# A change to a kernel

A Trainium2 kernel in raw Bass. Each change is traced through the code before it is run; then its result is given, and at the end why.

## The inputs

From the reference program:

~~~python
D_MODEL = 2048
BATCH = 1
SEQ = 256
DEPTH = 1
HEAD_DIM = 64
Q_BLOCK = 128
RMS_EPS = 1e-6
MASK_VALUE = -1e30
ALIBI_MAX_EXP = 8.0
FOX_HEADS = 7
NSA_HEADS = 8
NSA_KV_GROUPS = 2
NSA_CMP_LEN = 32
NSA_CMP_STRIDE = 16
NSA_SEL_BLOCK = 64
NSA_TOP_N = 16
NSA_WINDOW = 512
NSA_FORCE_SCORE = 1e4
DIL_CONFIGS = ((128, 1), (512, 4), (2048, 16))
DIL_HEADS_PER_GROUP = 3
DIL_HEADS = DIL_HEADS_PER_GROUP * len(DIL_CONFIGS)
DIFF_HEADS = 4
DIFF_QK_DIM = 64
DIFF_V_DIM = 2 * DIFF_QK_DIM
MIX_WIDTH = (FOX_HEADS + NSA_HEADS + DIL_HEADS) * HEAD_DIM + DIFF_HEADS * DIFF_V_DIM
D_FF = ((8 * D_MODEL + 3 * 256 - 1) // (3 * 256)) * 256
NSA_KV = NSA_KV_GROUPS * HEAD_DIM
N_IN = sum(w for _, w in IN_SPLITS)
CHUNK = 64
N_MEM = 256
NORM_EPS = 1e-6
NEG_INF = -1e30
A_HEADS = 8
A_HEAD_DIM = 128
A_WIDTH = A_HEADS * A_HEAD_DIM
A_LEFT_CHUNKS = 8
A_BAND = (A_LEFT_CHUNKS + 1) * CHUNK
REL_CLIP = 128
B_HEADS = 16
B_HEAD_DIM = 64
B_WIDTH = B_HEADS * B_HEAD_DIM
DECAY_LORA = 64
def setup_inputs(seed=0):
    out = dict(first_inputs(seed))
    for name, value in second_inputs(seed + 1).items():
        if name != "x":
            out[name + "_2"] = value
    return out
def setup_inputs(seed=0):
    import zlib
    import numpy as np
    out = dict(_drawn_inputs(seed))
    spreads = {}
    factors = {'norm_mix_g': 8.0,
     'norm_ffn_g': 7.757,
     'fox_f_bias': 3.138,
     'nsa_cmp_pos': 6.67,
     'diff_lambda': 3.861,
     'diff_subln_g': 8.0,
     'a_q_g_2': 8.0,
     'a_k_g_2': 8.0,
     'b_mu_w_2': 64.0,
     'b_k_k_2': 64.0,
     'b_k_a_2': 11.862,
     'b_ln_b_2': 22.434,
     'mem_norm_g_2': 8.0,
     'c_q_g_2': 8.0,
     'c_k_g_2': 8.0,
     'a_rel_bias_2': 8.0,
     'b_w2_2': 5.679,
     'b_ln_w_2': 4.788}
    for name, (base, spread) in spreads.items():
        noise = np.random.default_rng([zlib.crc32(name.encode()), seed]).standard_normal(out[name].shape)
        drawn = base * np.exp(spread * noise) if base else spread * noise
        out[name] = jnp.asarray(drawn.astype(out[name].dtype))
    for name, factor in factors.items():
        out[name] = (out[name] * factor).astype(out[name].dtype)
    return out
~~~

## The kernel

This version passes the check below. Parts that the changes do not touch are left out, as marked.

~~~python
import concourse.bass as bass
from concourse import mybir
from contextlib import ExitStack
import numpy as np
P = 128
SEQ = 256
TT = SEQ // P
D = 2048
KT = D // P
DH = 64
FOX, NSA, DIL, DIFF = 7, 8, 9, 4
N_CMP = 15
# ... lines 13 to 15 left out
CH = 512
# ... lines 17 to 26 left out
PLAN = {}
def plan_loads():
    at = 0
# ... lines 30 to 38 left out
    at = 0
# ... lines 40 to 52 left out
PAIRS = ([("fd", t, FD_Q + t, FD_K + t) for t in range(8)] + [("slc", t, NSA_Q + t, SLCK) for t in range(4)]
# ... lines 54 to 66 left out
N_FILL, N_PRE, PRE_MM = 30, 160, 12
# ... lines 68 to 92 left out
def unit_of(load, q=0):
    if load >= N_BLOCK1:
        g = END1 + 4 * (load - N_BLOCK1) + q
# ... lines 96 to 116 stand in the diff
            for k in range(q, b):
                at_mm[u, k] = i
# ... lines 119 to 122 left out
    high = {at: [] for at in order}
    low = {at: [] for at in order}
    ahead = [unit_of(FILL), unit_of(FILL) + 1]
    for v in range(unit_of(FILL) + 2, end + 2):
        i = at_mm[v - 2, PER_UNIT - 1]
        first, first_low = (at_mm[v, 0], at_mm[v, 8]) if v < end else (len(order) - 1, len(order) - 1)
# ... lines 129 to 169 left out
    for k, (i, q, of) in enumerate(HOSTED_UNITS):
# ... lines 171 to 228 left out
def w_in_columns():
# ... lines 230 to 232 left out
    at, r = 0, {}
# ... lines 234 to 237 left out
    order = [r["fox_q"], r["dil_q"], r["nsa_q"].reshape(8, 64)[pair].ravel(), r["diff_q"],
# ... lines 239 to 241 left out
    order = np.concatenate(order)
# ... lines 243 to 251 left out
    def __init__(self, engine, semaphore, start=0):
        self.engine, self.semaphore, self.n = engine, semaphore, start
# ... lines 254 to 257 left out
    def wait(self):
        self.engine.wait_ge(self.semaphore, self.n)
def hybrid_blocks(nc, A, out):
    ctx = ExitStack()
    with ctx:
# ... lines 263 to 275 left out
        psum = ctx.enter_context(nc.psum_tensor("psum", [P, 8, CH], F32))
# ... lines 277 to 289 left out
        ident, ones, tri = const("ident"), const("ones"), const("tri")
# ... lines 291 to 300 left out
        at = 12288 + N_TAB * TAB_W
# ... lines 302 to 350 left out
        sums = small(2 * NPAIR * TT).rearrange("p (m i) -> p m i", m=TT)
# ... lines 352 to 368 left out
        ada_tmp = sb("ada_tmp", CH)
# ... lines 370 to 376 left out
        S = {n: sem(n) for n in (
            "x_in", "vec_in", "const_in", "mem_unit0", "mem_unit1", "mem_unit2", "mem_unit3", "mem_done", "mem_in1", "acc_free",
            "dve_step", "act_step", "ada_step", "ada_sum", "mod_ready",
            "c_exp", "stat_ready", "root_ready", "norm_ready", "tr_ready", "tr_free",
            "tabs_in0", "tabs_in1", "w1_in", "ada_in0", "ada_in1", "ada_in2", "ada_in3", "early_used", "mem_saved", "piece_used", "gate_exp", "gate_done", "f_abs", "f_ln", "logf_ready",
            "crow_sum", "crow_ready",
# ... lines 383 to 394 left out
        s_ = S
# ... lines 396 to 408 left out
        def tokens(at, n=W3):
# ... lines 410 to 413 left out
        y_a, y_c, y_b = tokens(0), tokens(TT * W3), tokens(2 * TT * W3)
# ... lines 415 to 430 left out
        row_slot = [arena[:, R0 + 10240 + s * W3:R0 + 10240 + (s + 1) * W3] for s in range(5)]
# ... lines 432 to 436 left out
        e_neg = shifted[1]
        lora = ada_tmp[:, 256:512]
# ... lines 439 to 445 stand in the diff
        S_tmp = row_slot[1][:, 704:768]
        b_masks = row_slot[2][:, 0:11 * DH]
        gmask = b_masks[:, 0:4 * DH].rearrange("p (a n) -> p a n", a=4)
        lev = b_masks[:, 4 * DH:10 * DH].rearrange("p (l n) -> p l n", l=6)
# ... lines 450 to 458 stand in the diff
        b_cst = vec[:, 176:176 + 130]
        btri, bind = b_cst[:, 0:P], b_cst[:, P:P + 2]
# ... lines 461 to 484 left out
        ya_hi, ya_lo = (parts(name, at_byte["arena"] + 4 * at, 4, 1024)
                        for name, at in (("ya_high", R0), ("ya_low", R0 + 6144)))
        ya_hi, ya_lo = ([w[:, c, 0:512].rearrange("p (a s) -> p a s", a=2) for c in range(4)] for w in (ya_hi, ya_lo))
# ... lines 488 to 499 left out
        def pool_block2(pool):
            def repeated(dst, name, i=0, n=W3):
                return pool.dma_start(dst, A[name][i:i + 1, 0:n].broadcast_to([P, n]))
            pool.wait_ge(s_["unit_done"], DOWN_U)
            repeated(early_row, "final_g", 0, D).then_inc(s_["row_early"], 16)
# ... lines 505 to 507 left out
            repeated(final_row, "final_g", 0, D).then_inc(s_["final_in"], 16)
# ... lines 509 to 511 left out
            pool.dma_start(ada_tmp[:, 0:256], A["vec2"][:, 512:768]).then_inc(s_["gain_in"], 16)
# ... lines 513 to 517 left out
            pool.dma_start(row_slot[3], A["w2a2"]).then_inc(s_["row_in3"], 16)
            for slot, i in ((4, 3), (0, 0), (1, 1), (2, 2)):
                repeated(row_slot[slot], "b_rows", i).then_inc(s_[f"row_in{slot}"], 16)
# ... lines 521 to 531 left out
            pool.wait_ge(s_["w0_used"], 1)
            repeated(row_slot[4], "b_rows", 4).then_inc(s_["row_in4"], 16)
# ... lines 534 to 540 stand in the diff
            repeated(row_slot[1], "b_rows", 6).then_inc(s_["row_in1"], 16)
            shift(2)
            pool.wait_ge(s_["lerp"], 3)
            for r in CHUNKS:
                pool.dma_start(b_masks[r, 0:10 * DH].rearrange("p (l n) -> p l n", n=DH),
# ... lines 546 to 553 stand in the diff
            def gate_load(b, nb):
                name = "gates_first" if b == 0 and nb < 2 else f"gates_in{b}"
                pool.dma_start(gate_block(b, nb), gates_dram[4 * UPS_ORDER[b] + nb].rearrange("p (m n) -> p m n", m=TT))\
# ... lines 557 to 562 stand in the diff
            for nb in range(2):
                gate_load(0, nb)
# ... lines 565 to 574 left out
            pool.wait_ge(s_["z_used"], 6)
            pool.dma_start(HF, x1_dram).then_inc(s_["x1_back"], 16)
        def act_block2(act, copy, final_squares, rounds, high, split_transposes, woven):
# ... lines 578 to 584 left out
            def read_c_q(i):
                act.wait_ge(s_["unit_done"], unit_of(PLAN["c_q"][0] + i, 3) + 1)
                copy(c_q[:, :, i * CH:(i + 1) * CH], psum[:, 2 * (i % 2):2 * (i % 2) + 2]).then_inc(s_["acc_free"], 1)
# ... lines 588 to 664 left out
            def between(t, step_name):
                for g, half in FILL_HIGH[t, step_name]:
                    half_high(g, half)
                for load, m in FILL_EVICT[t, step_name]:
                    evict(load, m)
# ... lines 670 to 718 left out
            def y_round(hi):
                bank = TRB + rounds[0] % 2
                rounds[0] += 1
                act.wait_ge(s_["tr_ready"], rounds[0])
                copy(hi, psum[:, bank].rearrange("p (k s) -> p k s", k=2)).then_inc(s_["z_split"], 1)
            def read_ux(t):
                act.wait_ge(s_["ux_sum"], t + 1)
                copy(UX.rearrange("p u n -> p (u n)"), psum[:, 7]).then_inc(s_["ux"], 1)
            def read_wz(t):
                act.wait_ge(s_["wz_sum"], t + 1)
                for c in range(2):
# ... lines 730 to 773 stand in the diff
                    split_transposes(4, z_half[0][0], first=4 * (s - 1))
                if s == 2:
# ... lines 776 to 788 left out
        def pe_block2(pe, mm, transposes, unit, split_product, woven, first_load, rounds):
# ... lines 790 to 831 left out
            def between(t, step_name):
                for g, a, b in FILL_PE[t, step_name]:
                    load, q = divmod(g - unit_of(FILL), 4)
                    whi = unit_hi[:, g % 2].rearrange("p (k n) -> p k n", n=CH)
                    wlo = ring_lo[:, g % RING].rearrange("p (k n) -> p k n", n=CH)
                    if a == 0:
                        pe.wait_ge(s_["unit_high"], g + 1)
                    for i in range(a, b):
                        m, part, k = i // 12, i // 4 % 3, i % 4
                        w, x = ((whi, z_hi), (whi, z_lo), (wlo, z_hi))[part]
                        if i == 8:
                            pe.wait_ge(s_["unit_low"], g + 1)
                        j = 2 * load + m
                        if q == 0 and i in (0, 12):
                            if j >= 3:
                                pe.wait_ge(s_["fill_free"], j - 2)
                            elif j == 2:
                                pe.wait_ge(s_["lora_raw"], 1)
                            else:
                                pe.wait_ge(s_["acc_free"], FIRST_ACC["c_q"] + 3)
                        ins = mm(psum[:, FILL_BANKS[j % 3]], x[:, 4 * q + k, m * P:(m + 1) * P], w[:, k],
                                 start=(q == 0 and i in (0, 12)), stop=(q == 3 and i in (11, 23)), skip_group_check=True)
                        if q == 3 and i == 11:
                            ins.then_inc(s_["fill_done"], 1)
                    if b == PER_UNIT:
                        ins.then_inc(s_["unit_done"], 1)
# ... lines 858 to 867 left out
            for p in range(N_PRE):
# ... lines 869 to 903 left out
                if p in (77, 80):
                    a = (77, 80).index(p)
                    if a == 0:
                        pe.wait_ge(s_["pt_ready"], A_UNITS[-1][0] + 1)
                        pe.wait_ge(s_["pv_read"], G0 + A_UNITS[-1][0] + 1)
                        pe.wait_ge(s_["row_in3"], 16)
# ... lines 910 to 918 left out
                if p == 84:
# ... lines 920 to 922 left out
                    for m in range(TT):
                        for t in range(8):
                            mm(psum[:, CB, t * 4 + 2 * m:t * 4 + 2 * m + 2], X1[:, m, t * P:(t + 1) * P], bind,
                               start=True, stop=True)
                    for m in range(TT):
                        for c in range(2):
                            ins = mm(psum[:, SB + 2 * m + c], btri, X1[:, m, c * CH:(c + 1) * CH], start=True, stop=True)
                    ins.then_inc(s_["cum_sum"], 1)
                between("pre", p)
            pe.wait_ge(s_["pre_done"], 1)
            def units(t):
# ... lines 934 to 947 stand in the diff
                    for r in CHUNKS:
                        ins = mm(psum[r, 7, u * P + DH:(u + 1) * P], DD[r, u, 1], b_a[r, m, hc], start=True, stop=True)
                ins.then_inc(s_["ux_sum"], 1)
            def o1_products(t):
                Gs = G2[t % 2]
                pe.wait_ge(s_["ux"], t + 1)
                for u, m, hc in units(t):
                    for r in CHUNKS:
                        mm(psum[r, 7, u * DH:(u + 1) * DH], Gs[r, u, 1], UX[r, u, 0:DH], start=True, stop=False)
# ... lines 957 to 972 stand in the diff
                    for u, r, hc, c2, kr in four_:
                        mm(psum[r, 2 + c2, at:at + DH], UX[kr, u, DH:P], b_b[kr, m, hc], start=True, stop=True)
                    for u, r, hc, c2, kr in four_:
                        mm(psum[r, 2 + c2, at + DH:at + P], b_b[kr, m, hc], UX[kr, u, 0:DH], start=True, stop=False)
                    for u, r, hc, c2, kr in four_:
                        ins = mm(psum[r, 2 + c2, at + DH:at + P], b_k[kr, m, hc], b_v[kr, m, hc], start=False, stop=True)
                ins.then_inc(s_["wz_sum"], 1)
# ... lines 980 to 985 stand in the diff
            def o2_products(t):
# ... lines 987 to 1011 stand in the diff
                            for h2 in range(2):
# ... lines 1013 to 1069 stand in the diff
            pe.wait_ge(s_["fill_free"], 2 * N_FILL - 1)
            def up(s, q):
                hi, lo = yT[s // 4]
                if q == 0:
                    pe.wait_ge(s_["acc_free"], acc + s + 1)
                if s == 1 and q == 0:
                    pe.wait_ge(s_["o2"], 8)
# ... lines 1077 to 1082 left out
            for s in range(12):
                if s in (1, 2):
                    pe.wait_ge(s_["z_used"], 4)
                    transposes(y_c, 4, 4 * (s - 1))
                if s == 7:
                    pe.wait_ge(s_["z_used"], 6)
# ... lines 1089 to 1104 left out
        def dve_block2(dve, step, scale_columns, split_transposes, z_rounds, low, low_half):
# ... lines 1106 to 1171 left out
            def finish(n, qt, t, w, y):
# ... lines 1173 to 1175 left out
                V.tensor_tensor(y[:, qt, 2 * t * w:(2 * t + 2) * w].rearrange("p (j d) -> p j d", j=2),
                                psum[:, OBS[n % 2], 0:2 * w].rearrange("p (j d) -> p j d", j=2),
                                f.unsqueeze(2).broadcast_to([P, 2, w]), ALU.mult).then_inc(s_["pv_read"], 1)
# ... lines 1179 to 1210 left out
            def gate_y(i):
                y = (y_a, y_c)[i // 2][:, :, (i % 2) * CH:(i % 2 + 1) * CH]
                dve.wait_ge(s_["fill_free"], 2 * (F_Z + i + 1))
                V.tensor_tensor(y, y, silu_z[i % 2].rearrange("p (m n) -> p m n", m=TT), ALU.mult).then_inc(s_["z_used"], 1)
# ... lines 1215 to 1221 left out
                    ins.then_inc(s_["unit_low"], 1)
            def between(t, step_name):
# ... lines 1224 to 1230 stand in the diff
            for p in range(N_PRE):
                if p == 0:
# ... lines 1233 to 1278 left out
                if p == 78:
                    dve.wait_ge(s_["lora_out"], 1)
                    dve.wait_ge(s_["row_in4"], 16)
                    V.tensor_tensor(X1, raw, over(row_slot[4]), ALU.add).then_inc(s_["zw_in"], 1)
                    dve.wait_ge(s_["zw_in"], 1)
                    V.tensor_copy(small0[:, 0:1], cst[:, 0:1]).then_inc(s_["w0_used"], 1)
                if p == 81:
                    dve.wait_ge(s_["lora_out"], 2)
                    dve.wait_ge(s_["row_in4"], 32)
# ... lines 1288 to 1325 left out
                if p == 114:
                    step.wait()
                    dve.wait_ge(s_["row_in4"], 48)
                    V.tensor_tensor(X2, X2, over(row_slot[2 + 2]), ALU.mult).then_inc(s_["rk_used"], 1)
                if p == 115:
                    dve.wait_ge(s_["rk_used"], 1)
# ... lines 1332 to 1361 left out
                between("pre", p)
            dve.wait_ge(s_["pre_done"], 1)
            dve.wait_ge(s_["masks_in"], 64)
            twice = ident2.unsqueeze(1).broadcast_to([P, 4, DH])
            def y_round(hi, lo):
                bank = TRB + z_rounds[0] % 2
                z_rounds[0] += 1
                dve.wait_ge(s_["z_split"], z_rounds[0])
                V.tensor_tensor(lo, psum[:, bank].rearrange("p (k s) -> p k s", k=2), hi.bitcast(F32), ALU.subtract)\
                    .then_inc(s_["tr_free"], 1)
# ... lines 1372 to 1382 stand in the diff
                if t:
                    dve.wait_ge(s_["o2_sum"], t)
                V.tensor_scalar(ST[:, 0], WZ[:, 0, 1], c_end[:, t, 0:1], None, ALU.mult).then_inc(s_["state"], 1)
            def next_state(t, c):
                dve.wait_ge(s_["state"], 3 * t + c)
                step(V.tensor_tensor(S_tmp, ST[:, c - 1], WZ[:, c, 1], ALU.add)); step.wait()
                dve.wait_ge(s_["st_sum"], 2 * t + c)
                step(V.tensor_tensor(S_tmp, S_tmp, psum[:, 7, 256 + c * DH:256 + (c + 1) * DH], ALU.add)); step.wait()
                V.tensor_scalar(ST[:, c], S_tmp, c_end[:, t, c:c + 1], None, ALU.mult).then_inc(s_["state"], 1)
            def read_o2(t):
                dve.wait_ge(s_["o2_sum"], t + 1)
                step.wait()
                for h2 in range(2):
                    hc = slice(t * P + h2 * DH, t * P + (h2 + 1) * DH)
                    bank = 2 + h2
                    step(V.tensor_tensor(y_b[DH:P, 0, hc], y_b[DH:P, 0, hc], psum[DH:P, bank, 0:DH], ALU.add))
                    ins = V.tensor_tensor(y_b[:, 1, hc], y_b[:, 1, hc], psum[:, bank, DH:P], ALU.add)
                    if h2 == 0:
                        step(ins)
# ... lines 1402 to 1464 stand in the diff
                return v[:, m].unsqueeze(2).broadcast_to([P, BH, DH])
            square = HF[:, 0:2048].rearrange("p (m n) -> p m n", m=TT)
            def group_norm(part):
# ... lines 1468 to 1472 left out
                elif part == 1:
# ... lines 1474 to 1479 left out
                elif part == 2:
# ... lines 1481 to 1483 left out
                    dve.wait_ge(s_["row_in4"], 64)
# ... lines 1485 to 1490 left out
                elif part == 4:
                    step.wait()
                    dve.wait_ge(s_["row_in3"], 32)
# ... lines 1494 to 1497 left out
                elif part == 6:
                    dve.wait_ge(s_["yb_ready"], 1)
                    for i in range(2):
                        y = y_b[:, :, i * CH:(i + 1) * CH]
                        dve.wait_ge(s_["fill_free"], 2 * (F_ZB + i + 1))
                        V.tensor_tensor(y, y, silu_zb[i].rearrange("p (m n) -> p m n", m=TT), ALU.mult)\
                            .then_inc(s_["z_used"], 1)
# ... lines 1505 to 1568 left out
        def _(sp):
# ... lines 1570 to 1597 left out
        def _(pool):
            pool.dma_start(mem_x[:, 0], A["mem"][0:P]).then_inc(s_["mem_in"], 16)
            for n in range(N_EARLY):
                buf, which, _ = early_of(n)
# ... lines 1602 to 1643 left out
        def _(act):
            step = Steps(act, s_["act_step"])
            rounds = [0]
            def copy(out_, in_, scale=1.0):
                return nc.scalar.activation(out_, in_, ACT.Copy, scale=scale)
# ... lines 1649 to 1895 left out
        def _(pe):
            rounds = [0]
            def transposes(src, n_tiles, first=0):
                for r in range(first // 2, (first + n_tiles) // 2):
                    bank = TRB + rounds[0] % 2
                    if rounds[0] >= 2:
                        pe.wait_ge(s_["tr_free"], rounds[0] - 1)
                    rounds[0] += 1
                    for j in range(2):
                        for m in range(TT):
                            k = 2 * r + j
                            ins = nc.tensor.transpose(psum[:, bank, (2 * j + m) * P:(2 * j + m + 1) * P],
                                                      src[:, m, k * P:(k + 1) * P], ident)
                    ins.then_inc(s_["tr_ready"], 1)
            mm = nc.tensor.matmul
# ... lines 1911 to 2083 left out
            def values(n):
                qt, p = UNIT_ORDER[n]
                kind, t, _, _ = PAIRS[p]
# ... lines 2087 to 2113 left out
            def hosted(n):
                for g, a, b in HOSTED_PE[n]:
# ... lines 2116 to 2122 left out
                    for u in range(a, b):
# ... lines 2124 to 2139 left out
                        if load is not None and load < 8:
                            for c in range(2):
                                cs = slice((2 * m + c) * P, (2 * m + c + 1) * P)
# ... lines 2143 to 2234 left out
        def _(dve):
# ... lines 2236 to 2244 left out
            def scale_columns(src, by):
                for c in range(4):
                    for m in range(TT):
                        cs = slice(c * CH, (c + 1) * CH)
# ... lines 2249 to 2414 left out
            def fox_table(n):
                qt, p = UNIT_ORDER[n]
                kind, t, _, _ = PAIRS[p]
# ... lines 2418 to 2425 left out
            def score(n):
                qt, p = UNIT_ORDER[n]
                kind, t, _, _ = PAIRS[p]
# ... lines 2429 to 2454 left out
            def items(x, w):
                return x.rearrange("p (i d) -> p i d", d=w)
# ... lines 2457 to 2684 left out
def layout(inputs):
    f = {k: np.asarray(v) for k, v in inputs.items()}
    one = {k: (v[0] if v.ndim and v.shape[0] == 1 else v) for k, v in f.items()}
# ... lines 2688 to 2696 left out
    fa, _ = PLAN["ffn"]
    loads[fa:fa + 22:2] = tiles(one["ffn_w_gate"])
    loads[fa + 1:fa + 22:2] = tiles(one["ffn_w_up"])
    da, _ = PLAN["down"]
# ... lines 2701 to 2709 left out
        at, n = VEC[name]
# ... lines 2711 to 2737 left out
    at = PLAN["ups"][0]
# ... lines 2739 to 2743 left out
def block2_arrays(one):
# ... lines 2745 to 2751 left out
    b_rows = np.stack([*one["b_mu_rkv_2"], one["b_w0_2"], one["b_a0_2"], one["b_k_k_2"], one["b_k_a_2"],
                       one["b_r_k_2"].reshape(-1), one["b_ln_w_2"], one["b_ln_b_2"]])
    s, c = np.arange(P)[:, None], np.arange(P)[None]
    same = s // 64 == c // 64
# ... lines 2756 to 2758 left out
    masks = np.concatenate([strict, incl, strict, incl, *levels], 1).astype(np.float32)
# ... lines 2760 to 2772 left out
~~~

## The check

Each version is built for the chip and then run in the instruction-level simulator with its race detector on. The run must end, and the outputs must be finite and agree with the reference within bounds. A version can fail by a data race, a semaphore race, a deadlock, NaN or inf, wrong values, a read of memory that it has not written, or a refusal by the build. The simulator fills memory that was never written with NaN and refuses most reads of bytes that still belong to an earlier tile.

## Change 1, to the kernel above

~~~diff
--- before.py
+++ after.py
@@ -96,21 +96,43 @@
         return g + (g >= LORA)
     return UNIT_AT[load, q]
 N_UNITS = unit_of(N_LOADS)
-STEPS = [("bt", 8), ("g", 9), ("p0", 8)]
-for _l in range(1, 6):
-    STEPS += [(f"p{_l}", 9), (f"d{_l}", 9)]
-LAST_STEPS = [("ux", 6), ("o1", 6), ("wz", 7), ("s1", 7), ("s2", 7), ("o2", 7)]
+PHASES = ["bt", "g", "p0"] + [f"{c}{_l}" for _l in range(1, 6) for c in "pd"]
+APART = 7
+REST = {"y": 8, "ux": 13, "o1": 14, "wz": 16, "state0": 17, "s1": 18, "s2": 19, "o2": 20}
+N_RUNS = 7 * APART + REST["o2"] + 1
+RUN_MM = [14] * 50 + [13] * 20
+def inverses(run):
+    return [(t, PHASES[run - APART * t]) for t in range(8) if 0 <= run - APART * t < len(PHASES)]
+def rest_of(run):
+    return {name: (run - at) // APART for name, at in REST.items()
+            if run >= at and (run - at) % APART == 0 and (run - at) // APART < 8}
+def count_levels():
+    masks, adds, products = {}, {}, {}
+    for run in range(N_RUNS):
+        for t, ph in inverses(run):
+            l = int(ph[1]) if ph[0] in "pd" else 0
+            if ph == "g":
+                masks[t, 0] = len(masks) + 1
+            if ph == "p0" or ph[0] == "d":
+                adds[t, l] = len(adds) + 1
+            if ph == "p0":
+                masks[t, 1] = len(masks) + 1
+            if ph[0] == "p" and l:
+                products[t, l] = len(products) + 1
+                if l < 5:
+                    masks[t, l + 1] = len(masks) + 1
+    return masks, adds, products
+MASK_AT, ADD_AT, PRODUCT_AT = count_levels()
 PER_UNIT = 24
 FILL_BANKS = (0, 1, 6)
 def plan_fill():
-    order = [("pre", p) for p in range(N_PRE)] + [(t, name) for t in range(8) for name, _ in STEPS]
-    order += [(8, name) for name, _ in LAST_STEPS]
+    order = [("pre", p) for p in range(N_PRE)] + [("run", r) for r in range(N_RUNS)]
     parts = {at: [] for at in order}
     at_mm = {}
     u, q = unit_of(FILL), 0
     end = unit_of(FILL + N_FILL)
     for i, (t, name) in enumerate(order):
-        n = PRE_MM if t == "pre" else dict(STEPS + LAST_STEPS)[name]
+        n = PRE_MM if t == "pre" else RUN_MM[name]
         while n and u < end:
             b = min(PER_UNIT, q + n)
             parts[t, name].append((u, q, b))
@@ -439,7 +461,7 @@
         lora_d = arena[:, R0 + 15360:R0 + 15360 + SEQ]
         c_end = arena[:, R0 + 15616:R0 + 15616 + 32].rearrange("p (t c) -> p t c", t=8)
         C2 = 2 * DH
-        ARs = [x.rearrange("p (c a n) -> p c a n", c=4, a=2) for x in (row_slot[0][:, 0:512], ada_tmp[:, 0:512])]
+        ARs = [x.rearrange("p (c a n) -> p c a n", c=4, a=2) for x in (row_slot[0][:, 0:512], ada_tmp[:, 0:512], row_slot[3][:, 512:1024])]
         BK = row_slot[0][:, 512:1024].rearrange("p (a s) -> p a s", a=2)
         WZ = row_slot[1][:, 0:512].rearrange("p (c a n) -> p c a n", c=4, a=2)
         ST = row_slot[1][:, 512:512 + 192].rearrange("p (c n) -> p c n", c=3)
@@ -450,9 +472,9 @@
         ident2 = b_masks[:, 10 * DH:11 * DH]
         XF = xn[:].rearrange("p m n -> p (m n)")
         G2 = [XF[:, at:at + 1024].rearrange("p (u a n) -> p u a n", u=4, a=4) for at in (0, 2816)]
-        DD = XF[:, 1024:1536].rearrange("p (u a n) -> p u a n", u=4, a=2)
-        Pm = XF[:, 1536:1792].rearrange("p (u n) -> p u n", u=4)
-        Lm = XF[:, 1792:2048].rearrange("p (u n) -> p u n", u=4)
+        DDs = [x.rearrange("p (u a n) -> p u a n", u=4, a=2) for x in (XF[:, 1024:1536], row_slot[3][:, 0:512])]
+        Pms = [x.rearrange("p (u n) -> p u n", u=4) for x in (XF[:, 1536:1792], row_slot[4][:, 0:256])]
+        Lms = [x.rearrange("p (u n) -> p u n", u=4) for x in (XF[:, 1792:2048], row_slot[4][:, 256:512])]
         Yb = XF[:, 2048:2304].rearrange("p (u n) -> p u n", u=4)
         UX = XF[:, 2304:2816].rearrange("p (u n) -> p u n", u=4)
         CHUNKS = [slice(c * DH, (c + 1) * DH) for c in range(2)]
@@ -534,7 +556,6 @@
             shift(1)
             pool.wait_ge(s_["a0_used"], 1)
             repeated(row_slot[4], "b_rows", 7).then_inc(s_["row_in4"], 16)
-            repeated(row_slot[3], "b_rows", 8).then_inc(s_["row_in3"], 16)
             pool.wait_ge(s_["lerp"], 1)
             repeated(row_slot[0], "b_rows", 5).then_inc(s_["row_in0"], 16)
             pool.wait_ge(s_["lerp"], 2)
@@ -546,8 +567,6 @@
                                A["masks"][r].rearrange("p (l n) -> p l n", n=P)[:, :, r]).then_inc(s_["masks_in"], 16)
                 a0 = CONST["ident"][0]
                 pool.dma_start(ident2[r], A["const"][r, a0:a0 + P][:, r]).then_inc(s_["masks_in"], 16)
-            pool.wait_ge(s_["rk_used"], 1)
-            repeated(row_slot[4], "b_rows", 9).then_inc(s_["row_in4"], 16)
             def gate_store(g):
                 pool.wait_ge(s_["fill_free"], 2 * (F_G + g + 1))
                 pool.dma_start(gates_dram[g], stage[g % 2]).then_inc(s_[f"stored{g % 2}"], 16)
@@ -557,6 +576,9 @@
                     .then_inc(s_[name], 16)
             for g in range(11):
                 gate_store(g)
+            pool.wait_ge(s_["ux_sum"], 8)
+            repeated(row_slot[4], "b_rows", 9).then_inc(s_["row_in4"], 16)
+            repeated(row_slot[3], "b_rows", 8).then_inc(s_["row_in3"], 16)
             for s in range(2):
                 pool.wait_ge(s_[f"stored{s}"], 32)
             pool.wait_ge(s_["o2"], 8)
@@ -730,44 +752,33 @@
                     ins = copy(WZ.rearrange("p (m c) a n -> p c m (a n)", m=TT)[:, c],
                                psum[:, 2 + c, 0:256].rearrange("p (m n) -> p m n", m=TT))
                 ins.then_inc(s_["wz"], 1)
-            for t in range(8):
-                AR = ARs[t % 2]
-                act.wait_ge(s_["bt_sum"], 2 * t + 1)
-                if t >= 2:
-                    act.wait_ge(s_["o2_sum"], t - 1)
-                for m in range(TT):
-                    ins = copy(AR[:, 2 * m:2 * m + 2].rearrange("p c a n -> p a c n"),
-                               psum[:, 4, m * 256:(m + 1) * 256].rearrange("p (a c n) -> p a c n", a=2, c=2))
-                ins.then_inc(s_["bt"], 1)
-                act.wait_ge(s_["bt_sum"], 2 * t + 2)
-                copy(BK.rearrange("p a n -> p (a n)"), psum[:, 5]).then_inc(s_["bt"], 1)
-                if t:
-                    read_ux(t - 1)
-                between(t, "bt")
-                between(t, "g")
-                between(t, "p0")
-                for l in range(1, 6):
-                    act.wait_ge(s_["p_sum"], 5 * t + l)
-                    copy(Pm.rearrange("p u n -> p (u n)"), psum[:, 4, 0:256]).then_inc(s_["p_mat"], 1)
-                    between(t, f"p{l}")
-                    if t and l == 1:
-                        read_wz(t - 1)
-                    if l == 4:
-                        act.wait_ge(s_["y_sum"], t + 1)
-                        copy(Yb.rearrange("p u n -> p (u n)"), psum[:, 7, 0:256]).then_inc(s_["y_mat"], 1)
-                    between(t, f"d{l}")
-            read_ux(7)
-            between(8, "ux")
-            between(8, "o1")
-            read_wz(7)
-            for r in range(2):
-                y_round(ya_hi[r])
-            between(8, "wz")
-            for r in range(2, 4):
-                y_round(ya_hi[r])
-            between(8, "s1")
-            between(8, "s2")
-            between(8, "o2")
+            for run in range(N_RUNS):
+                for t, ph in inverses(run):
+                    if ph == "bt":
+                        act.wait_ge(s_["bt_sum"], 2 * t + 1)
+                        if t >= 3:
+                            act.wait_ge(s_["o2_sum"], t - 2)
+                        for m in range(TT):
+                            ins = copy(ARs[t % 3][:, 2 * m:2 * m + 2].rearrange("p c a n -> p a c n"),
+                                       psum[:, 2, m * 256:(m + 1) * 256].rearrange("p (a c n) -> p a c n", a=2, c=2))
+                        ins.then_inc(s_["bt"], 1)
+                        act.wait_ge(s_["bt_sum"], 2 * t + 2)
+                        copy(BK.rearrange("p a n -> p (a n)"), psum[:, 3]).then_inc(s_["bt"], 1)
+                    elif ph[0] == "p" and ph != "p0":
+                        act.wait_ge(s_["p_sum"], PRODUCT_AT[t, int(ph[1])])
+                        copy(Pms[t % 2].rearrange("p u n -> p (u n)"), psum[:, 4, 0:256]).then_inc(s_["p_mat"], 1)
+                rest = rest_of(run)
+                if "y" in rest:
+                    act.wait_ge(s_["y_sum"], rest["y"] + 1)
+                    copy(Yb.rearrange("p u n -> p (u n)"), psum[:, 7, 0:256]).then_inc(s_["y_mat"], 1)
+                if "ux" in rest:
+                    read_ux(rest["ux"])
+                if "wz" in rest:
+                    read_wz(rest["wz"])
+                if rest.get("wz") == 7 or rest.get("state0") == 7:
+                    for r in (0, 1) if "wz" in rest else (2, 3):
+                        y_round(ya_hi[r])
+                between("run", run)
             ups, w_o = unit_of(PLAN["ups"][0]), unit_of(PLAN["w_o"][0])
             for s in range(12):
                 if s in (1, 2):
@@ -934,14 +945,17 @@
                 return [(u, u % 2, slice(t * P + (u // 2) * DH, t * P + (u // 2 + 1) * DH)) for u in range(4)]
             def y_products(t):
                 if t:
-                    pe.wait_ge(s_["state"], 3 * t)
+                    pe.wait_ge(s_["qt"], t)
                 for u, m, hc in units(t):
                     for r in CHUNKS:
                         ins = mm(psum[r, 7, u * DH:(u + 1) * DH], G2[t % 2][r, u, 2], b_v[r, m, hc], start=True, stop=True)
                 ins.then_inc(s_["y_sum"], 1)
             def ux_products(t):
-                pe.wait_ge(s_["dd"], 6 * t + 6)
+                DD = DDs[t % 2]
+                pe.wait_ge(s_["dd"], ADD_AT[t, 5])
                 pe.wait_ge(s_["y_mat"], t + 1)
+                if t:
+                    pe.wait_ge(s_["state"], 3 * t)
                 for u, m, hc in units(t):
                     for r in CHUNKS:
                         mm(psum[r, 7, u * P:u * P + DH], DD[r, u, 1], Yb[r, u], start=True, stop=True)
@@ -957,16 +971,16 @@
                     for r in CHUNKS:
                         ins = mm(psum[r, 7, u * DH:(u + 1) * DH], Gs[r, u, 3], b_v[r, m, hc], start=False, stop=True)
                 ins.then_inc(s_["o1_sum"], 1)
-                pe.wait_ge(s_["g_mask"], min(t + 2, 8))
-                if t:
-                    pe.wait_ge(s_["o2"], t)
+                if t < 7:
+                    pe.wait_ge(s_["dd"], ADD_AT[t + 1, 2])
                 for u, m, _ in units(t):
                     for c, r in enumerate(CHUNKS):
-                        ins = mm(psum[CHUNKS[u // 2], 2 + c, m * DH:(m + 1) * DH], UX[r, u, DH:P], Gs[r, u, 1],
+                        ins = mm(psum[CHUNKS[u // 2], (7, 5)[c], 256 + m * DH:256 + (m + 1) * DH], UX[r, u, DH:P], Gs[r, u, 1],
                                  start=True, stop=True)
                 ins.then_inc(s_["qt_sum"], 1)
             def wz_products(t):
                 pe.wait_ge(s_["qt"], t + 1)
+                pe.wait_ge(s_["g_mask"], min(t + 3, 8))
                 for m in range(TT):
                     four_ = [(u, CHUNKS[u // 2], units(t)[u][2], c2, CHUNKS[c2]) for u in (m, m + 2) for c2 in range(2)]
                     at = m * P
@@ -980,6 +994,7 @@
             def state_products(t, c):
                 pe.wait_ge(s_["wz"], t + 1)
                 pe.wait_ge(s_["state"], 3 * t + c)
+                pe.wait_ge(s_["y_mat"], min(t + 2, 8))
                 for r in CHUNKS:
                     ins = mm(psum[r, 7, 256 + c * DH:256 + (c + 1) * DH], WZ[r, c, 0], ST[r, c - 1], start=True, stop=True)
                 ins.then_inc(s_["st_sum"], 1)
@@ -987,25 +1002,22 @@
                 pe.wait_ge(s_["state"], 3 * t + 3)
                 for c in range(1, 4):
                     for h2, r in enumerate(CHUNKS):
-                        ins = mm(psum[CHUNKS[c % 2], 2 + h2, (c // 2) * DH:(c // 2 + 1) * DH], ARs[t % 2][r, c, 1], ST[r, c - 1],
+                        ins = mm(psum[CHUNKS[c % 2], 2 + h2, (c // 2) * DH:(c // 2 + 1) * DH], ARs[t % 3][r, c, 1], ST[r, c - 1],
                                  start=True, stop=True)
                 ins.then_inc(s_["o2_sum"], 1)
-            for t in range(8):
+            def key_transposes(t):
+                if t:
+                    pe.wait_ge(s_["g_mask"], t)
+                if t >= 3:
+                    pe.wait_ge(s_["o2"], t - 2)
                 cs = slice(t * P, (t + 1) * P)
-                AR = ARs[t % 2]
-                if t:
-                    pe.wait_ge(s_["dd"], 6 * t)
                 for r, order in enumerate((((b_a, 0), (b_r, 0), (b_a, 1), (b_r, 1)),
                                            ((b_b, 0), (b_b, 1), (b_k, 0), (b_k, 1)))):
                     for i, (src, m) in enumerate(order):
-                        ins = nc.tensor.transpose(psum[:, 4 + r, i * P:(i + 1) * P], src[:, m, cs], ident)
+                        ins = nc.tensor.transpose(psum[:, 2 + r, i * P:(i + 1) * P], src[:, m, cs], ident)
                     ins.then_inc(s_["bt_sum"], 1)
-                if t:
-                    ux_products(t - 1)
-                between(t, "bt")
+            def key_products(t):
                 pe.wait_ge(s_["bt"], 2 * t + 2)
-                if t >= 2:
-                    pe.wait_ge(s_["o2"], t - 1)
                 for m in range(TT):
                     for a in range(2):
                         for c in range(2):
@@ -1013,57 +1025,73 @@
                                 r = CHUNKS[h2]
                                 ins = mm(psum[CHUNKS[c], 2 + h2, m * 256 + a * C2:m * 256 + (a + 1) * C2],
                                          BK[r, a, m * P + c * DH:m * P + (c + 1) * DH],
-                                         AR[r, 2 * m + c].rearrange("p a n -> p (a n)"), start=True, stop=True)
+                                         ARs[t % 3][r, 2 * m + c].rearrange("p a n -> p (a n)"), start=True, stop=True)
                 ins.then_inc(s_["g_prod"], 1)
-                between(t, "g")
-                pe.wait_ge(s_["l_mask"], 6 * t + 1)
+            def bank5_free(n):
+                if n:
+                    pe.wait_ge(s_["dd"], n)
+            def first_add(t):
+                pe.wait_ge(s_["l_mask"], MASK_AT[t, 0])
+                bank5_free(ADD_AT[t, 0] - 1)
                 for u in range(4):
                     for r in CHUNKS:
-                        ins = mm(psum[r, 5, u * DH:(u + 1) * DH], Lm[r, u], ident[r, r], start=True, stop=True)
+                        ins = mm(psum[r, 5, u * DH:(u + 1) * DH], Lms[t % 2][r, u], ident[r, r], start=True, stop=True)
                 ins.then_inc(s_["dd_sum"], 1)
-                if t:
-                    o1_products(t - 1)
-                between(t, "p0")
-                for l in range(1, 6):
-                    pe.wait_ge(s_["l_mask"], 6 * t + l + 1)
-                    pe.wait_ge(s_["dd"], 6 * t + l)
-                    for u in range(4):
+            def level_product(t, l):
+                pe.wait_ge(s_["l_mask"], MASK_AT[t, l])
+                pe.wait_ge(s_["dd"], ADD_AT[t, l - 1])
+                if PRODUCT_AT[t, l] > 1:
+                    pe.wait_ge(s_["p_mat"], PRODUCT_AT[t, l] - 1)
+                for u in range(4):
+                    for r in CHUNKS:
+                        ins = mm(psum[r, 4, u * DH:(u + 1) * DH], Lms[t % 2][r, u], DDs[t % 2][r, u, 0], start=True, stop=True)
+                ins.then_inc(s_["p_sum"], 1)
+            def level_add(t, l):
+                DD, Pm = DDs[t % 2], Pms[t % 2]
+                pe.wait_ge(s_["p_mat"], PRODUCT_AT[t, l])
+                bank5_free(ADD_AT[t, l] - 1)
+                if t and l >= 3:
+                    pe.wait_ge(s_["qt"], t)
+                for u in range(4):
+                    if l < 5:
                         for r in CHUNKS:
-                            ins = mm(psum[r, 4, u * DH:(u + 1) * DH], Lm[r, u], DD[r, u, 0], start=True, stop=True)
-                    ins.then_inc(s_["p_sum"], 1)
-                    between(t, f"p{l}")
-                    pe.wait_ge(s_["p_mat"], 5 * t + l)
-                    for u in range(4):
-                        if l < 5:
-                            for r in CHUNKS:
-                                mm(psum[r, 5, u * C2:u * C2 + DH], DD[r, u, 1], Pm[r, u], start=True, stop=True)
-                        for r in CHUNKS:
-                            ins = mm(psum[r, 5, u * C2 + DH:(u + 1) * C2], Pm[r, u], DD[r, u, 1], start=True, stop=True)
-                    ins.then_inc(s_["dd_sum"], 1)
-                    if t and l == 1:
-                        wz_products(t - 1)
-                    if t and l in (2, 3):
-                        state_products(t - 1, l - 1)
-                    if l == 4:
-                        if t:
-                            o2_products(t - 1)
-                        y_products(t)
-                    between(t, f"d{l}")
-            ux_products(7)
-            between(8, "ux")
-            o1_products(7)
-            between(8, "o1")
-            wz_products(7)
-            pe.wait_ge(s_["z_used"], 2)
-            transposes(y_a, 4)
-            between(8, "wz")
-            state_products(7, 1)
-            transposes(y_a, 4, 4)
-            between(8, "s1")
-            state_products(7, 2)
-            between(8, "s2")
-            o2_products(7)
-            between(8, "o2")
+                            mm(psum[r, 5, u * C2:u * C2 + DH], DD[r, u, 1], Pm[r, u], start=True, stop=True)
+                    for r in CHUNKS:
+                        ins = mm(psum[r, 5, u * C2 + DH:(u + 1) * C2], Pm[r, u], DD[r, u, 1], start=True, stop=True)
+                ins.then_inc(s_["dd_sum"], 1)
+            for run in range(N_RUNS):
+                for t, ph in inverses(run):
+                    if ph == "bt":
+                        key_transposes(t)
+                    elif ph == "g":
+                        key_products(t)
+                    elif ph == "p0":
+                        first_add(t)
+                    elif ph[0] == "p":
+                        level_product(t, int(ph[1]))
+                    else:
+                        level_add(t, int(ph[1]))
+                rest = rest_of(run)
+                if "y" in rest:
+                    y_products(rest["y"])
+                if "ux" in rest:
+                    ux_products(rest["ux"])
+                if "o1" in rest:
+                    o1_products(rest["o1"])
+                if "wz" in rest:
+                    wz_products(rest["wz"])
+                if "s1" in rest:
+                    state_products(rest["s1"], 1)
+                if "s2" in rest:
+                    state_products(rest["s2"], 2)
+                if "o2" in rest:
+                    o2_products(rest["o2"])
+                if rest.get("wz") == 7:
+                    pe.wait_ge(s_["z_used"], 2)
+                    transposes(y_a, 4)
+                if rest.get("state0") == 7:
+                    transposes(y_a, 4, 4)
+                between("run", run)
             pe.wait_ge(s_["tr_free"], rounds[0])
             base, acc = PLAN["ups"][0], FIRST_ACC["ups"]
             pe.wait_ge(s_["qt"], 8)
@@ -1224,7 +1252,7 @@
                 for g, half in FILL_LOW[t, step_name]:
                     half_low(g, half)
             def level_mask(t, l):
-                V.tensor_tensor(Lm, G2[t % 2][:, :, 0], lev[:, l].unsqueeze(1).broadcast_to([P, 4, DH]), ALU.mult)\
+                V.tensor_tensor(Lms[t % 2], G2[t % 2][:, :, 0], lev[:, l].unsqueeze(1).broadcast_to([P, 4, DH]), ALU.mult)\
                     .then_inc(s_["l_mask"], 1)
             raw = psum[:, SB:SB + 4].rearrange("p (m b) n -> p m (b n)", m=TT)
             acc = FIRST_ACC["c_q"]
@@ -1372,11 +1400,17 @@
             def read_o1(t):
                 cs = slice(t * P, (t + 1) * P)
                 dve.wait_ge(s_["o1_sum"], t + 1)
+                dve.wait_ge(s_["qt_sum"], t + 1)
                 step(V.tensor_copy(y_b[:, :, cs].rearrange("p m (j d) -> p m j d", j=2),
                                    psum[:, 7, 0:256].rearrange("p (j m d) -> p m j d", j=2, m=TT)))
-                dve.wait_ge(s_["qt_sum"], t + 1)
-                added = ARs[t % 2].rearrange("p (m c) a n -> p m c a n", m=TT)[:, :, :, 1]
-                V.tensor_tensor(added, added, psum[:, 2:4, 0:P].rearrange("p c (m n) -> p m c n", m=TT), ALU.add).then_inc(s_["qt"], 1)
+                added = ARs[t % 3].rearrange("p (m c) a n -> p m c a n", m=TT)[:, :, :, 1]
+                for c in range(2):
+                    ins = V.tensor_tensor(added[:, :, c], added[:, :, c],
+                                          psum[:, (7, 5)[c], 256:384].rearrange("p (m n) -> p m n", m=TT), ALU.add)
+                    if c == 0:
+                        step(ins)
+                step.wait()
+                ins.then_inc(s_["qt"], 1)
             def first_state(t):
                 dve.wait_ge(s_["wz"], t + 1)
                 dve.wait_ge(s_["c_end"], 1)
@@ -1402,63 +1436,57 @@
                         step.wait()
                 step.wait()
                 ins.then_inc(s_["o2"], 1)
-            for t in range(8):
-                between(t, "bt")
-                dve.wait_ge(s_["g_prod"], t + 1)
-                if t >= 2:
-                    dve.wait_ge(s_["qt_sum"], t - 1)
-                V.tensor_tensor(G2[t % 2].rearrange("p u a n -> p u (a n)"), psum[:, 2:4].rearrange("p h (m n) -> p (h m) n", m=TT),
-                                gmask.rearrange("p a n -> p (a n)").unsqueeze(1).broadcast_to([P, 4, 4 * DH]), ALU.mult)\
-                    .then_inc(s_["g_mask"], 1)
-                dve.wait_ge(s_["g_mask"], t + 1)
-                if t:
-                    dve.wait_ge(s_["ux_sum"], t)
-                level_mask(t, 0)
-                dve.wait_ge(s_["l_mask"], 6 * t + 1)
-                step(V.tensor_tensor(DD[:, :, 1], Lm, twice, ALU.add))
-                between(t, "g")
-                dve.wait_ge(s_["dd_sum"], 6 * t + 1)
-                step.wait()
-                V.tensor_tensor(DD[:, :, 0], psum[:, 5, 0:256].rearrange("p (u n) -> p u n", u=4), twice, ALU.add)\
-                    .then_inc(s_["dd"], 1)
-                level_mask(t, 1)
-                if t:
-                    read_o1(t - 1)
-                between(t, "p0")
-                for l in range(1, 6):
-                    if l < 5:
-                        dve.wait_ge(s_["p_sum"], 5 * t + l)
-                        level_mask(t, l + 1)
-                    if t and l == 2:
-                        first_state(t - 1)
-                    if t and l in (3, 4):
-                        next_state(t - 1, l - 2)
-                    if t and l == 5:
-                        read_o2(t - 1)
-                    between(t, f"p{l}")
-                    dve.wait_ge(s_["dd_sum"], 6 * t + l + 1)
-                    new = psum[:, 5].rearrange("p (u a n) -> p u a n", u=4, a=2)
-                    dve.wait_ge(s_["dd"], 6 * t + l)
-                    if l < 5:
-                        V.tensor_tensor(DD, DD, new, ALU.add).then_inc(s_["dd"], 1)
-                    else:
-                        V.tensor_tensor(DD[:, :, 1], DD[:, :, 1], new[:, :, 1], ALU.add).then_inc(s_["dd"], 1)
-                    between(t, f"d{l}")
-            between(8, "ux")
-            read_o1(7)
-            between(8, "o1")
-            first_state(7)
-            for r in range(2):
-                y_round(ya_hi[r], ya_lo[r])
-            between(8, "wz")
-            next_state(7, 1)
-            for r in range(2, 4):
-                y_round(ya_hi[r], ya_lo[r])
-            between(8, "s1")
-            next_state(7, 2)
-            between(8, "s2")
-            read_o2(7)
-            between(8, "o2")
+            for run in range(N_RUNS):
+                for t, ph in inverses(run):
+                    DD = DDs[t % 2]
+                    if ph == "g":
+                        dve.wait_ge(s_["g_prod"], t + 1)
+                        if t >= 2:
+                            dve.wait_ge(s_["qt_sum"], t - 1)
+                            dve.wait_ge(s_["ux_sum"], t - 1)
+                        V.tensor_tensor(G2[t % 2].rearrange("p u a n -> p u (a n)"),
+                                        psum[:, 2:4].rearrange("p h (m n) -> p (h m) n", m=TT),
+                                        gmask.rearrange("p a n -> p (a n)").unsqueeze(1).broadcast_to([P, 4, 4 * DH]), ALU.mult)\
+                            .then_inc(s_["g_mask"], 1)
+                        dve.wait_ge(s_["g_mask"], t + 1)
+                        level_mask(t, 0)
+                        dve.wait_ge(s_["l_mask"], MASK_AT[t, 0])
+                        step(V.tensor_tensor(DD[:, :, 1], Lms[t % 2], twice, ALU.add))
+                    elif ph == "p0":
+                        dve.wait_ge(s_["dd_sum"], ADD_AT[t, 0])
+                        step.wait()
+                        V.tensor_tensor(DD[:, :, 0], psum[:, 5, 0:256].rearrange("p (u n) -> p u n", u=4), twice, ALU.add)\
+                            .then_inc(s_["dd"], 1)
+                        level_mask(t, 1)
+                    elif ph[0] == "p":
+                        l = int(ph[1])
+                        if l < 5:
+                            dve.wait_ge(s_["p_sum"], PRODUCT_AT[t, l])
+                            level_mask(t, l + 1)
+                    elif ph[0] == "d":
+                        l = int(ph[1])
+                        dve.wait_ge(s_["dd_sum"], ADD_AT[t, l])
+                        new = psum[:, 5].rearrange("p (u a n) -> p u a n", u=4, a=2)
+                        dve.wait_ge(s_["dd"], ADD_AT[t, l - 1])
+                        if l < 5:
+                            V.tensor_tensor(DD, DD, new, ALU.add).then_inc(s_["dd"], 1)
+                        else:
+                            V.tensor_tensor(DD[:, :, 1], DD[:, :, 1], new[:, :, 1], ALU.add).then_inc(s_["dd"], 1)
+                rest = rest_of(run)
+                if "o1" in rest:
+                    read_o1(rest["o1"])
+                if "state0" in rest:
+                    first_state(rest["state0"])
+                if "s1" in rest:
+                    next_state(rest["s1"], 1)
+                if "s2" in rest:
+                    next_state(rest["s2"], 2)
+                if "o2" in rest:
+                    read_o2(rest["o2"])
+                if rest.get("wz") == 7 or rest.get("state0") == 7:
+                    for r in (0, 1) if "wz" in rest else (2, 3):
+                        y_round(ya_hi[r], ya_lo[r])
+                between("run", run)
             dve.wait_ge(s_["o2"], 8)
             yh = heads(y_b)
             def per_head(m, v):
~~~

### Trace

1. Hunks in order.
   - Plan: `PHASES`, `REST`, `RUN_MM`, `MASK_AT`, `ADD_AT`, `PRODUCT_AT` and the `plan_fill` keys.
   - `ARs` gets a third buffer, `row_slot[3][:, 512:1024]`.
   - `DDs`, `Pms` and `Lms` are doubled into `row_slot[3]` and `row_slot[4]`.
   - Pool: `b_rows` 8 and 9 are loaded later, behind `ux_sum` 8.
   - ACT: a run loop. Transposes now land in banks 2 and 3.
   - PE: new waits in y, ux, o1, wz and state. The qt product moves to columns 256:384 of banks 7 and 5. A run loop replaces the old one.
   - DVE: `level_mask`, `read_o1` and a run loop.

2. Plan arithmetic. There are 13 phases: bt 0, g 1, p0 2, p1 3, d1 4, ... p5 11, d5 12. `N_RUNS` = 49 + 20 + 1 = 70, and `RUN_MM` has 70 entries. Fill matmuls are 160·12 + 700 + 260 = 2880 = 30·4·24, so all units are placed. The old total after "pre" was 8·115 + 40 = 960, the same. Keys `("run", r)` match `between("run", run)`.

3. Do the counts match emission order? Two units share a run as (bt,p3), (g,d3), (p0,p4), (p1,d4), (d1,p5), (p2,d5), and d2 stands alone. No run holds two adds or two products. DVE emits masks at g, p0 and p1 to p4, the same places as `count_levels`, with the older t first. The first additions are p0(0)=1, d1(0)=2, d2(0)=3, d3(0)=4, p0(1)=5. The indices agree on all engines.

4. Bank 4. `level_product` waits `p_mat` at `PRODUCT_AT - 1`, so ACT's previous read is over. `Pms[t%2]` is overwritten only after a newer product, which PE issues behind the older `level_add`. Matmuls complete in program order, as the Trainium skill's TensorE page states, so this closes.

5. Bank 5. `bank5_free(ADD_AT - 1)` covers the previous DVE read. qt for t=0 writes bank 5 in run 14 after `dd >= ADD_AT[1, 2]`, the add of run 13. The next add, d3(1) in run 15, waits `qt >= 1`. At t=7, `ux_products` has already waited `ADD_AT[7, 5]`.

6. Bank 7 for unit t uses y at 8, ux at 13, o1 at 14, y(t+1) at 15, s1 at 18, s2 at 19 and ux(t+1) at 20.
   - y(t+1) waits `qt` t+1, so both reads in `read_o1` precede it.
   - s1 waits `y_mat` t+2, so ACT's read of y(t+1) is over.
   - ux(t+1) waits `state` 3t+3, so the DVE reads of the state sums are over.
   - Could DVE read o1 while PE still writes qt into bank 7? `qt_sum` is now waited before the copy, which closes it.

7. Row tiles. The last o1 matmul is rows 64:128 into partitions 64:128 of bank 7. qt with c=0 uses rows 0:64, and at u=2 it writes the same bank and partitions. Could they overlap? Four qt matmuls come between them. u=1,c=0 reuses the array tile of u=0,c=0, and starts and ends are in program order. So u=2,c=0 starts after u=0,c=0 ends, and that end is no earlier than the o1 end. Within qt, bank 7 takes only row tile 0 and bank 5 only row tile 1. No overlap remains.

8. Banks 2 and 3 for unit t: bt(t+2) at 14, g(t+2) at 15, wz(t) at 16, o2(t) at 20, bt(t+3) at 21.
   - `key_transposes` waits `g_mask` t and, from t=3, `o2` t-2, which is o2(t-3).
   - wz waits `g_mask` min(t+3, 8).
   - wz(6) has no bt(8) ahead of it to wait for o2(5). It waits `qt` 7 from run 56, and the DVE queue issues `read_o2(5)` in run 55. ScalarE and VectorE queues are strict FIFO, and `read_o2` ends with `step.wait()` covering its earlier parts. Its final add sits before that of `read_o1`, which has its own steps in between. `step.wait()` inside `read_o1(6)` stands after the last add, so this rests on DVE order. The printed code already signals only the last of several DVE or ACT reads (`ins.then_inc`), so the dependence is narrow.

9. SBUF lifetimes.
   - `G2[t%2]` is rewritten at 7t+1. Its last readers are o1 and qt of t-2 at 7t, closed by `qt_sum` t-1.
   - `DDs[t%2]` has its last reader in ux(t-2) at 7t-1, closed by `ux_sum` t-1. The same wait covers `Lms`.
   - `ARs[t%3]` is rewritten by ACT after `o2_sum` t-2, which is o2(t-3). That in turn follows the DVE addition through `qt` and `state`.
   - BK is rewritten after the bt sum, which PE issues behind `g_mask` t and therefore behind the previous key products.
   - UX is written in run 20 of the next ux, and wz reads it in run 16. Yb is rewritten at 15, after ux at 13.

10. `row_slot[3]` held `w2a2`, read by PE around p 77 to 80. Slot 4 held row 7, read by DVE at p 114. The new tenants start at t=1, after `pre_done`. Pool reloads both after `ux_sum` 8. The last uses are DDs[1] in ux(7) itself, Pms and Lms before it, and ARs[2] in o2(5), run 55 against run 62. `row_in4` still counts 16, 32, 48, 64, and `row_in3` counts 16, 32. The removed `rk_used` pool wait is implied.

11. Deadlock. Each of these PE waits refers to an earlier run: `state` 3t comes from 7t+12 before ux at 7t+13; `o2` t-2 from run 7t-1; `qt` t from 7t+7 before d3 at 7t+8; `state` 3t+3 from run 19 before o2 at 20. Outside `between`, the PE products that ACT and DVE wait for are issued before PE's `between`. Pool's `ux_sum` wait stands after the first eleven gate stores, and no printed run waits for its rows.

12. The ends. `transposes(y_a, 4)` waits `z_used` 2 in run 65 with 65 fill matmuls left, where 28 were left before. Both are below the 96 of the last load, so the same loads are complete on PE. The placement of `gate_y` is left out. Run 66 needs `tr_free` from DVE's run 65, which is reached. TRB is not printed; wz(7) has already waited `qt` 8 and `p_mat` is done, so banks 4 and 5 are idle.

13. `read_o1` shapes: `added[:, :, c]` is [P, 2, 64] and `psum[:, bank, 256:384]` is [P, 2, 64], with one PSUM input and an fp32 SBUF output. This is legal. The DVE reads of DD after the g step are covered by `step.wait()` in p0.

14. Weighing. No printed line yields a fault. The riskiest access is qt in banks 7 and 5, closed by the `dd` wait, by the moved `qt_sum` wait, and by the `qt` waits in `level_add` and `y_products`. What remains is the hidden fill placement and hidden uses of the old names. The forecast is a pass.

Verdict before the run: it passes the check (chance of passing: 77 in 100).

### Result

The version failed with a data race.

~~~text
PsumBankConflict: PSUM bank conflict (core 0): PE WRITE(psum) and the earlier PE WRITE(psum) both use PSUM bank 7, partitions 64-95, and nothing orders them: the earlier instruction is PE instruction #9312 and engine PE is only synchronized with PE instructions through #9266. PSUM collision: two Tensor Engine matmuls from different row tiles (stationary operands at SBUF partitions 64 and 0, tiling mode 64x64) write the same PSUM bank quadrant (partitions 64-127 and 64-127) without ordering. The PE array runs different row tiles of one tiling mode concurrently; on trn2 this is NRT error 1004 (PSUM_COLLISION) at 4 or more fp32 columns per matmul and silently wrong sums at 1-2 columns.
Prior Instruction I-14173 :  PE Matmult out=[dt.float32@psum_set+265920:[[4096, 64], [1, 64]]] in=[dt.float32@arena_set+1419328:[[22000, 64], [1, 64]], dt.float32@xn_set+263104:[[4096, 64], [1, 64]]] start_tensor_calc=False stop_tensor_calc=True tile_size=(64, 64) tile_position=(64, 64)  update:S[o1_sum]++1
Current Instruction I-14179 :  PE Matmult out=[dt.float32@psum_set+265984:[[4096, 64], [1, 64]]] in=[dt.float32@xn_set+576:[[4096, 64], [1, 64]], dt.float32@xn_set+2624:[[4096, 64], [1, 64]]] start_tensor_calc=True stop_tensor_calc=True tile_size=(64, 64) tile_position=(0, 64) 
~~~

## Trying a fix

The message pairs two TensorE writes into bank 7, partitions 64-127. The earlier one, I-14173, carries `o1_sum`: stationary rows 64:128, columns 192:256, the last o1 matmul (u=3). The current one, I-14179, reads UX at offset 2624 = 2304 + 2·128 + 64 and writes from column 256: qt with u=2, c=0, from rows 0:64. The diff moved qt from banks 2 and 3 to `(7, 5)[c]`, beside o1, and left only a `dd` wait between. Step 7 leaned on program order through the intervening matmuls, but that supplies no ordering across row tiles. The repair can make TensorE wait for o1 to complete. `o1_sum` at t + 1 is exactly that and keeps the new banks. Elsewhere bank 5 is fenced by `dd` and `qt`, y by `qt`, and banks 2 and 3 keep one row tile each between full-height transposes.

~~~diff
--- before.py
+++ after.py
@@ -972,4 +972,5 @@
                         ins = mm(psum[r, 7, u * DH:(u + 1) * DH], Gs[r, u, 3], b_v[r, m, hc], start=False, stop=True)
                 ins.then_inc(s_["o1_sum"], 1)
+                pe.wait_ge(s_["o1_sum"], t + 1)
                 if t < 7:
                     pe.wait_ge(s_["dd"], ADD_AT[t + 1, 2])
~~~

The `o1_sum` increment belongs to the last o1 matmul, so waiting for t + 1 puts every o1 write of that unit before the first qt write, for all eight units. The producer stands directly ahead on the same queue, so no deadlock arises, and no semaphore count changes. Later bank 7 writes already follow `qt`. The remaining risk is a second fault that this early stop hid, in the later lifetimes or in left-out fill placement and final loads. Chance of passing: 79 in 100.

The patched version passed the check.

The pass confirms that ordering qt after o1 removes the reported conflict, and the check found no second fault behind it; the patched version was not run on a chip. The patch cures the fault and keeps the new banks. It gives up the overlap of o1 with all of qt, though the products with c=1, which write bank 5, and those of u=0 and u=1 in bank 7 share no bank and quadrant with another row tile of o1. The same wait placed inside the qt loop, before the first product of u=2, would order the reported pair too; that form was not run.

## Why change 1 failed

Different row tiles of one tiling mode may not access one bank and quadrant at once, and software must synchronise them: the message states this, and so does the Trainium skill's PSUM page. In the passing kernel qt wrote banks `2 + c` while o1 wrote bank 7, so the two never met. The page reports error 1004 for such an overlap at four or more columns. Whether this pair, with four small matmuls between, overlaps on a chip was not tested.

The trace in hindsight. Step 7 named the exact pair and closed it wrongly: "So u=2,c=0 starts after u=0,c=0 ends". This assumed that a matmul reusing an array tile starts only when the previous one has finished writing. The Trainium skill's TensorE page says otherwise of back-to-back matmuls: the drain of one overlaps the fill of the next. It also shows different row tiles running concurrently. Step 14 repeated the error when it called the qt access in bank 7 closed: the waits it lists order DVE's reads and other writers, not the preceding o1 write.

The printed code would have settled it. After `ins.then_inc(s_["o1_sum"], 1)` PE waits only for `dd`, an event of earlier additions, and at t=7 not even that. Nothing PE waited on there follows from the last o1 product.

Step 7 did find that the two share a bank and partitions, and its remark that within qt each bank takes one row tile holds.

To carry over. When a tiled matmul's output moves into a bank that another row tile has just written, compare row tile, bank and quadrant with the preceding matmuls. Where bank, quadrant and tiling mode are the same and the row tiles differ, require a wait between them that follows from the earlier write's completion, or an explicit drain; program order and disjoint columns do not suffice.
